# A change to a kernel

A Trainium2 kernel in raw Bass. Each change is traced through the code before it is run; then its result is given, and at the end why.

## The inputs

From the reference program:

~~~python
D_MODEL = 1024
BATCH = 1
SEQ = 512
DEPTH = 2
N_HEADS = 16
HEAD_DIM = 64
A_HEADS = 8
B_HEADS = 8
MOBA_BLOCK = 256
MOBA_TOPK = 3
MOBA_Q_CHUNK = 64
IDX_HEADS = 16
IDX_DIM = 64
DSA_TOPK_MAX = 256
DSA_Q_CHUNK = 128
DILATED_PATTERNS = ((128, 1), (512, 4), (2048, 16))
REL_BUCKETS = 32
REL_MAX_DIST = 128
D_FF = 2816
CONV_WIDTH = 3
RMS_EPS = 1e-6
DEPTH_2 = 1
CTX_LEN = 256
GRID_W = 64
BRANCH_WIDTH = 512
N_BRANCH = 3
A_KV_HEADS = 2
WINDOW = 128
B_KV_HEADS = 2
C_HEADS = 4
C_DK = 128
C_DV = 128
CHUNK = 64
BLOCK = 128
CONV_W = 3
ROPE_THETA = 10000.0
AXIS_ROPE_DIM = HEAD_DIM // 2
N_MOD = 6
EPS = 1e-6
NEG_BIG = -1e30
PROJ_SIZES = (A_HEADS * HEAD_DIM, A_KV_HEADS * HEAD_DIM, A_KV_HEADS * HEAD_DIM,
              B_HEADS * HEAD_DIM, B_KV_HEADS * HEAD_DIM, B_KV_HEADS * HEAD_DIM,
              C_HEADS * C_DK, C_HEADS * C_DK, C_HEADS * C_DK, C_HEADS * C_DV, C_HEADS * C_DV,
              N_BRANCH * D_MODEL)
PROJ_WIDTH = sum(PROJ_SIZES)
def setup_inputs(seed=0):
    out = dict(first_inputs(seed))
    for name, value in second_inputs(seed + 1).items():
        if name != "x":
            out[name + "_2"] = value
    return out
def setup_inputs(seed=0):
    import zlib
    import numpy as np
    out = dict(_drawn_inputs(seed))
    spreads = {}
    factors = {'idx_k_norm': 4.696,
     'attn_norm': 2.96,
     'final_norm': 2.809,
     'ctx_2': 4.4,
     'b_mod_2': 2.826,
     'norm_mix_2': 7.284,
     'norm_ffn_2': 9.971,
     'sink_a_2': 8.0,
     'qn_b_2': 8.0,
     'kn_b_2': 8.0,
     'gn_c_2': 8.0,
     'b_dw_2': 23.633}
    for name, (base, spread) in spreads.items():
        noise = np.random.default_rng([zlib.crc32(name.encode()), seed]).standard_normal(out[name].shape)
        drawn = base * np.exp(spread * noise) if base else spread * noise
        out[name] = jnp.asarray(drawn.astype(out[name].dtype))
    for name, factor in factors.items():
        out[name] = (out[name] * factor).astype(out[name].dtype)
    return out
~~~

## The kernel

This version passes the check below. Parts that the changes do not touch are left out, as marked.

~~~python
import math
from contextlib import ExitStack
import numpy as np
import concourse.bass as bass
from concourse import mybir
F = mybir.dt.float32
R = mybir.dt.float32r
U8 = mybir.dt.uint8
ALU = mybir.AluOpType
ACT = mybir.ActivationFunctionType
AX = mybir.AxisListType
S = 512
D = 1024
KD = 8
# ... lines 15 to 41 left out
def gate_unit(n):
    m, br = MERGE[n]
    return ("win", 32 + 8 * br + m)
def weight_units():
    out = []
    def block(up, down):
        for half in range(2):
            for j in range(HALF):
                n = half * HALF + j
                out.append((up, n))
                out.append((up, 22 + n))
# ... lines 53 to 59 stand in the diff
    out += [("wq1", 8 * i + p) for p in range(8) for i in range(2)]
    out += [("wo1", m) for m in range(16)]
    block("up1", "dn1")
    for n in [4, 5, 10, 11] + [0, 1, 2, 3] + [6, 7, 8, 9]:
        out.append(("win", n))
    out += [("win", n) for n in (12, 16, 24, 20, 28)]
    for h in range(5):
        out += [gate_unit(n) for n in range(*EARLY[h])]
        if 0 < h < 4:
            out += [("win", base + h) for base in (16, 20, 24, 12, 28)]
    for n, (m, br) in enumerate(MERGE):
        if n >= N_EARLY:
            out.append(gate_unit(n))
        out.append(("wbr", 8 * br + m))
# ... lines 74 to 80 stand in the diff
    KTS[f"wo{_l}"] = 4
class Signal:
    def __init__(self, sem):
        self.sem, self.n, self.value, self.counting = sem, 0, {}, True
    def up(self, step, by=1):
        self.n += by
        self.value[step] = self.n
        return self.sem, by
    def at(self, step):
        return self.sem, 0 if self.counting else self.value[step]
# ... lines 91 to 98 left out
        self.do, self.seen = do, {}
    def wait_ge(self, sem, value):
        if self.seen.get(id(sem), 0) < value:
            self.do.wait_ge(sem, value)
            self.seen[id(sem)] = value
# ... lines 104 to 107 left out
def build_in(nc, t, out, ctx):
    signals = []
    def signal(name):
        signals.append(Signal(ctx.enter_context(nc.semaphore(name))))
# ... lines 112 to 116 left out
    def sb(name, shape, dt=F, at=None):
        n = int(np.prod(shape[1:])) * (1 if dt == U8 else 4)
        n = (n + 63) // 64 * 64
        if at is None:
            off = top[0]
            top[0] += n
        else:
            off = at
        assert off + n <= nc.sbuf_usable_end, (name, off + n)
        return nc.alloc_sbuf_tensor_at(name, list(shape), dt, offset=off)
    psum = ctx.enter_context(nc.psum_tensor("psum", [128, 4096], F))
    ps = [psum[:, i * 1024:i * 1024 + 1024] for i in range(4)]
    bank = [psum[:, i * 512:i * 512 + 512] for i in range(8)]
# ... lines 130 to 154 left out
    hf = [sb(f"hf{i}", [128, S]) for i in range(2)]
# ... lines 156 to 170 left out
    mixL = sb("mixL", [128, 8, S], R)
    qk_at = top[0]
    qT = sb("qT", [128, 3, S])
    kT = sb("kT", [128, 3, S])
    kHr = sb("kHr", [128, 2, S], R, at=qk_at)
# ... lines 176 to 182 stand in the diff
    rsT = sb("rsT", [128, 4, 16])
    sco = [None] + [sb(f"sco{i}", [128, 128 * (i + 1)]) for i in range(1, 4)]
    m8 = sb("m8", [128, 8])
    qiS = [sb(f"qi{c}", [128, 2, 384], R, at=mix_at + 3072 * c) for c in range(8)]
    kiH, kiL = [sb(f"ki{x}", [128, S], R, at=mix_at + 24576 + 2048 * (x == "L")) for x in "HL"]
# ... lines 188 to 305 left out
    ident = C("ident")
# ... lines 307 to 313 left out
    w_hi, w_lo, gemm = signal("w_hi"), signal("w_lo"), signal("gemm")
    ev_a, ev_v = signal("ev_a"), signal("ev_v")
    eps_s, x_s, sq_s, ss_v, ss_p, tot = (signal(x) for x in ("eps_s", "x_s", "sq_s", "ss_v", "ss_p", "tot"))
    rs_ln, rs_s, hf_s, hh_s, hs_s, hl_v, hl_p = (
# ... lines 318 to 321 left out
    sc_mm, sc_rl, sc_acc, tk_s = signal("sc_mm"), signal("sc_rl"), signal("sc_acc"), signal("tk_s")
    vt_mm, vt_c = signal("vt_mm"), signal("vt_c")
    at_b = signal("at_b")
    at_s, at_bz, at_i, at_m, at_x, at_r, at_p, at_t, at_c, at_pv, at_fh, at_low = (
        signal("at_" + x) for x in ("s", "bz", "i", "m", "x", "r", "p", "t", "c", "pv", "fh", "low"))
    ah_p, qk_l = signal("ah_p"), signal("qk_l")
    up_s, rt_mm, rt_c = signal("up_s"), signal("rt_mm"), signal("rt_c")
# ... lines 329 to 345 left out
    at = {u: n for n, u in enumerate(units)}
# ... lines 347 to 370 left out
    def ac_high(ac, n):
        if n < len(units):
            ac.wait_ge(*d_raw[n % NR].at(n))
            if n in apart:
                ac.wait_ge(*gemm.at(at["wout", 0]))
            elif n >= NH:
                ac.wait_ge(*gemm.at(unit_before(n)))
            ac.do.activation(flat_of(wHb, n), flat_of(rawb, n), ACT.Copy).then_inc(*w_hi.up(n))
# ... lines 379 to 383 left out
    def pe_steps(pe, n, parts, group):
# ... lines 385 to 387 left out
        for k in range(kt):
# ... lines 389 to 395 left out
            if k == kt - 1:
                ins.then_inc(*gemm.up(n))
# ... lines 398 to 404 left out
    def norm_ready(pe, z, split):
        def ready(k):
            pe.wait_ge(*hl_v.at((z, k, 1) if z == "ffn2" else (z, k)))
# ... lines 408 to 431 left out
    def ac_scale(ac, z, n, to=rs):
# ... lines 433 to 437 left out
        ac.do.activation(to[:, :n], to[:, :n], ACT.Exp, scale=-0.5).then_inc(*rs_s.up(z))
# ... lines 439 to 454 left out
        ins = pe.do.matmul(bank[7][:, tokens(t)], C("ones"), ssum[:, tokens(t)], start=True, stop=k == 7)
# ... lines 456 to 460 left out
    def ac_half_scale(ac, z, t):
# ... lines 462 to 466 left out
        ac.do.activation(rs[:, tokens(t)], rs[:, tokens(t)], ACT.Exp, scale=-0.5).then_inc(*rs_s.up((z, t)))
    def pe_last_tiles(pe, z, key, ns, high, low, ready):
        for t in range(2):
            for m in (6, 7):
                n = ns[m - 6]
                if t == 0:
                    pe.wait_ge(*low_at(n))
                    pe.wait_ge(*x_s.at((key, m - 3)))
                elif m == 6:
                    pe.wait_ge(*x_s.at((key, 5)))
                else:
                    pe.wait_ge(*x_s.at((key, 6, 0)))
                part = (lambda k, t=t: high(k)[:, tokens(t)], lambda k, t=t: low(k)[:, tokens(t)],
                        bank[tile_banks[m, t]][:, tokens(t)], ready)
                last = size(n)[0] - 1
# ... lines 482 to 487 left out
    def ve_half_tile(ve, key, n, m, t, scale):
        ve.wait_ge(*(gemm.at(n) if t else half_a.at((key, m))))
        ve.wait_ge(*x_before(key, m))
        x_ = xt(m)[:, tokens(t)]
        ve.do.scalar_tensor_tensor(x_, bank[tile_banks[m, t]][:, tokens(t)], scale, x_, ALU.mult,
                                   ALU.add).then_inc(*x_s.up((key, m) if t else (key, m, 0)))
    def ve_half_norm(ve, k, t):
        if k >= 2:
            ve.wait_ge(*hl_v.at(("ffn2", k - 2, t)))
# ... lines 497 to 502 left out
    def ve_half_low(ve, k, t):
        ve.wait_ge(*hh_s.at(("ffn2", k, t)))
        ve.do.scalar_tensor_tensor(hL[:, k, tokens(t)], hf[k % 2][:, tokens(t)], shift_f(k),
                                   hH[:, k, tokens(t)].bitcast(F), ALU.add, ALU.subtract).then_inc(*hl_v.up(("ffn2", k, t)))
    def ac_gain(ac, z, k):
        ac.do.activation(hH[:, k, :], xt(k), ACT.Identity, scale=M(z, k, k + 1)).then_inc(*hh_s.up((z, k)))
    def ve_gain(ve, z, k):
        ve.wait_ge(*hh_s.at((z, k)))
        ve.do.scalar_tensor_tensor(hL[:, k, :], xt(k), M(z, k, k + 1), hH[:, k, :].bitcast(F), ALU.mult,
                                   ALU.subtract).then_inc(*hl_v.up((z, k)))
    def pe_factor(pe, layer):
        pe.wait_ge(*rs_s.at(f"attn{layer}"))
# ... lines 515 to 518 left out
    def ve_factor(ve, layer):
# ... lines 520 to 522 left out
        ve.do.tensor_copy(rsT[:].rearrange("p a b -> p (a b)"), bank[7][:, 0:64]).then_inc(*rt_c.up(layer))
# ... lines 524 to 552 left out
    def ac_begin(ac):
        ac.wait_ge(*d_raw[0].at(0))
        ac.do.activation(flat_of(wHb, 0)[:, 0:512], flat_of(rawb, 0)[:, 0:512], ACT.Copy).then_inc(*half_hi.up(0))
        ac.do.activation(flat_of(wHb, 0)[:, 512:1024], flat_of(rawb, 0)[:, 512:1024], ACT.Copy).then_inc(*w_hi.up(0))
# ... lines 557 to 590 left out
    class Unit:
        def __init__(self, layer, u, name, index, kind, c, half=0):
            self.layer, self.u, self.n, self.kind, self.c, self.half = layer, u, at[name, index], kind, c, half
            self.name, self.index = name, index
            self.bank = bank[u] if name == "we" and u < 2 else bank[2 + u % 2]
# ... lines 596 to 607 stand in the diff
    SPLIT = (0, 1)
    def q_half(p, low):
        n_ = 2 * (p % 3) + low
        a = 128 * (n_ % 3)
        return [q_rows[n_ // 3][:, b * N_SLOT + a:b * N_SLOT + a + 128] for b in range(4)]
# ... lines 613 to 623 left out
        return x.kind in ("q", "k") and x.layer in SPLIT
    def low_done(x):
        return ev_v.at(x.n) if x.layer else qk_l.at(x.n)
    def qkv(layer, kind, p):
        return next(x for x in fill[layer] if x.kind == kind and x.c == p)
    def evicted(x):
        if x.kind == "ki":
            return ev_v.at((x.n, "w"))
        if is_split(x):
# ... lines 633 to 665 stand in the diff
        for what, n in layer_order(a):
            if what == "ticks":
                for _ in range(n):
                    next(ticks)
            elif what == "half":
                next(steps)
            elif what == "index" and index is not None:
                index(n)
            elif what == "keep" and keep is not None:
                for _ in range(n):
                    next(keep, None)
        for rest in (ticks, steps):
# ... lines 678 to 688 stand in the diff
            return lambda k: mixH[:, 4 * half + k, :], lambda k: mixL[:, 4 * half + k, :], ready
        def values(x):
            g, H, L = x.c // 4, *(b[x.n % 3][:, :1024].rearrange("p (k o) -> p k o", k=2) for b in (wHb, wLb))
# ... lines 692 to 702 stand in the diff
                    ins = pe.do.matmul(o, hH[:, k, rows], L[:, kk, :], start=False, stop=k == KD - 1)
# ... lines 704 to 717 stand in the diff
            if x.u >= (2 if layer else 4):
                pe.wait_ge(*evicted(fill[layer][x.u - 2]))
            if x.kind == "wo":
                high, low, ready = mixed(x.half)
# ... lines 722 to 731 stand in the diff
                    pe_factor(pe, 0)
                if i == 3 and x.kind == "qi" and x.c == 5:
# ... lines 734 to 748 stand in the diff
                if i == 1 and x.u and is_split(before_):
                    full, high, _ = split_of(before_)
                    ac.wait_ge(*qk_s.at(before_.n))
# ... lines 752 to 759 stand in the diff
                ac.wait_ge(*gemm.at(x.n))
                for u in range(2):
                    r_ = slice(64 * u, 64 * u + 64)
                    ac.do.activation(turned(qiS[x.c][r_, u, :]), in_blocks(x.bank[r_, late]), ACT.Copy).then_inc(*ev_a.up((x.n, u)))
                if x.c == 1:
# ... lines 765 to 791 stand in the diff
    def ve_fill(ve, layer):
        for x in fill[layer]:
            for i in range(x.ticks):
                if i == 3 and x.u and layer and is_split(fill[layer][x.u - 1]):
                    y_ = fill[layer][x.u - 1]
                    full, high, low = split_of(y_)
                    ve.wait_ge(*qk_h.at(y_.n))
                    ve.do.tensor_tensor(low, full, high.bitcast(F), ALU.subtract).then_inc(*ev_v.up(y_.n))
                if i == x.ticks // 2 and x.u:
                    ve_low(ve, fill[layer][x.u - 1].n + 3)
                if i < x.ticks - 1:
                    yield
            if x.kind == "qi":
                for u in range(2):
                    r_, other = slice(64 * u, 64 * u + 64), slice(64 - 64 * u, 128 - 64 * u)
                    ve.wait_ge(*ev_a.at((x.n, u)))
                    ve.do.tensor_tensor(turned(qiS[x.c][other, u, :]), in_blocks(x.bank[r_, late]),
                                        turned(qiS[x.c][r_, u, :].bitcast(F)), ALU.subtract).then_inc(*ev_v.up((x.n, u) if u == 0 else x.n))
# ... lines 810 to 815 left out
            elif x.kind in ("q", "k"):
                ve.wait_ge(*gemm.at(x.n))
                ve.wait_ge(*rs_s.at(f"attn{layer}"))
                if is_split(x):
                    if x.c:
                        ve.wait_ge(*low_done(qkv(layer, x.kind, x.c - 1)))
# ... lines 822 to 829 left out
                if x.c >= 3:
                    ve.wait_ge(*at_s.at((attn[layer].key, 4 * (x.c - 3) + 3)))
                if x.kind == "q":
                    ve.do.scalar_tensor_tensor(turned(qT[:, x.c % 3, :]), in_blocks(x.bank), -0.125, in_blocks(rs[:]),
# ... lines 834 to 840 stand in the diff
                    ve_gain(ve, f"ffn{layer}", x.c - 1)
                ve_add(ve, (x.name, x.half), x.c, x.bank, x.n)
                if x.half and x.c == 7:
                    ve_gain(ve, f"ffn{layer}", 7)
            if x.u == len(fill[layer]) - 1:
                ve_low(ve, x.n + 3)
            yield
    def sp_fill(sp, layer):
        for x in fill[layer]:
            for i in range(x.ticks):
                if i == x.ticks // 2 and x.u:
                    sp_raw(sp, fill[layer][x.u - 1].n + 6)
                if i < x.ticks - 1:
                    yield
            if x.u == len(fill[layer]) - 1:
# ... lines 856 to 862 left out
    def pe_index_key(pe):
        pe.wait_ge(*ik_sq.at(0))
        pe.do.matmul(bank[6], C("blk"), sq[0][:], start=True, stop=True).then_inc(*ik_mm.up(0))
        pe.wait_ge(*ev_v.at((at["we", 0], "t")))
# ... lines 867 to 871 left out
    def ac_index_key(ac):
        ac.wait_ge(*ev_v.at((at["we", 0], "k2")))
# ... lines 874 to 876 left out
        ac.do.activation(ssum[:], bank[6], ACT.Ln, scale=1.0 / 64, bias=eps_t[:, 0:1]).then_inc(*ik_ln.up(0))
        ac.wait_ge(*ik_ln.at(0))
        ac.do.activation(ssum[:], ssum[:], ACT.Exp, scale=-0.5).then_inc(*ik_rs.up(0))
        ac.wait_ge(*ik_k.at(0))
        ac.do.activation(kiH[:], kiT, ACT.Copy).then_inc(*ik_h.up(0))
    def ve_index_factors(ve):
# ... lines 883 to 885 left out
        ve.wait_ge(*gemm.at(k))
        ve.do.tensor_tensor(kiT[0:64, :], bank[0][0:64, :], rs[0:64, :], ALU.mult).then_inc(*ev_v.up((k, "k")))
        ve.do.tensor_tensor(kiT[64:128, :], bank[0][0:64, :], rs[0:64, :], ALU.mult).then_inc(*ev_v.up((k, "k2")))
        ve.do.scalar_tensor_tensor(hf[0][64:80, :], bank[0][64:80, :], 0.25, rs[64:80, :], ALU.mult,
                                   ALU.mult).then_inc(*ev_v.up((k, "w")))
        ve.wait_ge(*ev_v.at((k, "w")))
        ve.do.tensor_tensor(turned(wit[64:80, :]), in_blocks(hf[0][64:80, :]), in_blocks(rs[64:80, :]),
                            ALU.mult).then_inc(*ev_v.up((k, "t")))
    def ve_index_key(ve):
        ve.wait_ge(*ik_rs.at(0))
        ve.wait_ge(*ev_v.at((at["we", 0], "k2")))
# ... lines 897 to 912 left out
    def pe_index(pe, n):
        i, c, W = index_item(n)
        pe.wait_ge(*ik_l.at(0))
        pe.wait_ge(*ev_v.at(at["we", 1 + c]))
        if n >= 3:
            pe.wait_ge(*sc_rl.at(n - 3))
        elif n == 0:
            pe.wait_ge(*ik_w.at(0))
        elif n == 1:
            pe.wait_ge(*ik_ln.at(0))
            pe.wait_ge(*rt_c.at(0))
        else:
            pe.wait_ge(*ev_v.at((at["we", 0], "t")))
            pe.wait_ge(*ev_v.at(at["we", 1]))
# ... lines 927 to 931 left out
    def ac_index(ac, n):
# ... lines 933 to 936 left out
        ac.do.activation(rl[:, n % 2, :, :W], ps[index_bank(n) // 2].rearrange("p (u n) -> p u n", u=2)[:, :, :W], ACT.Relu,
                         scale=0.125).then_inc(*sc_rl.up(n))
    def ve_index(ve, n):
        i, c, W = index_item(n)
        ve.wait_ge(*sc_rl.at(n))
# ... lines 942 to 994 left out
    def pe_wide_turn(pe, s, n):
# ... lines 996 to 998 left out
        else:
            pe.wait_ge(*ev_a.at(unit2("q", 0, 0)))
# ... lines 1001 to 1005 left out
    def pe_wide(pe):
        for s in range(wide_n + 2):
            if s < wide_n:
# ... lines 1009 to 1011 left out
                else:
                    pe.wait_ge(*ev_a.at(unit2("q", 0, 2)))
# ... lines 1014 to 1017 left out
                else:
                    pe.wait_ge(*ev_a.at((at["win", 4], "ctx")))
# ... lines 1020 to 1032 left out
            for q in (s - 3, s - 2) if s % 2 and s > 1 else ():
# ... lines 1034 to 1038 left out
                pe.wait_ge(*ev_a.at(unit2("q", 1, 0)))
# ... lines 1040 to 1042 left out
                for k in range(nb):
                    for u in range(2):
                        c0 = 64 * u
                        ins = pe.do.matmul(bank[7][c0:c0 + 64, 128 * i:128 * i + 128], v_rows(g, parts[u][k])[:, c0:c0 + 64],
                                           PUs[q % 2][(u * nb + k) // 4][:, (u * nb + k) % 4, :], start=k == 0, stop=k == nb - 1)
                ins.then_inc(*at_pv.up(("wide", q)))
# ... lines 1049 to 1056 left out
    def ac_wide_turn(ac, s, n):
# ... lines 1058 to 1060 left out
        if s > 1:
            ac.wait_ge(*at_pv.at(("wide", s - 2)))
        elif s:
            ac.wait_ge(*d_x[1].at("park"))
        ac.do.activation(PUs[s % 2][n][:, 0:w_, :], bank[5 + k % 2][:, :128 * w_].rearrange("p (e n) -> p e n", n=128),
                         ACT.Copy).then_inc(*at_c.up(("wide", s, n)))
    def ac_wide(ac):
        for s in range(wide_n + 2):
# ... lines 1069 to 1090 left out
            if s >= 2 and (s - 2) % 4 == 3:
                q = s - 2
                g, c, _ = wide_at(q)
                ac.wait_ge(*at_pv.at(("wide", q)))
# ... lines 1095 to 1097 left out
                ac.do.activation(mixed2[:, 4 * g + c, :], bank[7], ACT.Copy).then_inc(*at_fh.up(("wide", q // 4)))
# ... lines 1099 to 1158 left out
    attn = (E0, C1)
    def shared(a, s):
        return () if a.layer else (0, 1) if s < 16 else (1,)
    def pe_pairs(pe, a):
        for s in range(35):
# ... lines 1164 to 1173 stand in the diff
                    pe.wait_ge(*at_c.at((a.key, s - 2)))
                pe.wait_ge(*low_done(qkv(a.layer, "q", p)))
                pe.wait_ge(*low_done(qkv(a.layer, "k", p)))
                for q in these:
                    i = a.block_of(q)
                    for n_, (low, high) in enumerate(((0, kHr), (1, kHr), (0, kLr)) if a.layer in SPLIT else ()):
# ... lines 1180 to 1190 left out
            if (p := a.end_of(s - 2)) is not None:
                if p >= 1:
                    pe.wait_ge(*at_low.at((a.key, p - 1)))
                values_ready(pe, a.layer, p)
                pe.wait_ge(*at_c.at((a.key, s - 2)))
# ... lines 1196 to 1202 stand in the diff
            if 1 <= s <= 32:
                q = s - 1
                for u in range(2):
                    pe.wait_ge(*(ah_p if u in shared(a, q) else at_p).at((a.key, q, u)))
# ... lines 1207 to 1210 left out
                for u in range(2):
                    for b in range(a.block_of(q) + 1):
                        ins = pe.do.transpose(a.turns_of(q)[:, u, b, :], Pr[:, q % 2, u, b * 128:b * 128 + 128], ident)
                ins.then_inc(*at_t.up((a.key, q)))
            yield
    def ac_pairs(ac, a):
        for s in range(35):
# ... lines 1218 to 1228 left out
            if (p := a.end_of(s - 2)) is not None:
                ac.wait_ge(*at_pv.at((a.key, p)))
                ac.do.activation(in_blocks(mixH[:, p, :]), turned(bank[7]), ACT.Copy).then_inc(*at_fh.up((a.key, p)))
            if 1 <= s <= 32:
# ... lines 1233 to 1235 left out
                if q % 4 == 0 and q:
                    ac.wait_ge(*at_pv.at((a.key, q // 4 - 1)))
                ac.do.activation(PT[:, :, 0:i + 1, i * 128:i * 128 + 128],
                                 a.turns_of(q), ACT.Copy).then_inc(*at_c.up((a.key, q)))
            if s < 32 and a.layer == 0:
                i = a.block_of(s)
                ac.wait_ge(*at_r.at((a.key, s)))
                for u in shared(a, s):
                    h = 2 * (s // 4) + u
                    p_ = Pr[:, s % 2, u, :128 * (i + 1)]
                    ac.do.activation(p_, p_, ACT.Identity, scale=den[:, h:h + 1, i]).then_inc(*ah_p.up((a.key, s, u)))
# ... lines 1247 to 1304 left out
    def ve_toeplitz(ve, a):
        def bias(h, i, s, u):
            if is_masked(a, s):
                ve.wait_ge(*at_bz.at((a.key, s, u)))
                return sq[u][:, :128 * (i + 1)]
# ... lines 1310 to 1317 stand in the diff
            po.do.tensor_tensor(low, full, high.bitcast(F), ALU.subtract).then_inc(*qk_l.up(x.n))
    def po_masked(po, a):
        steps = [s for s in range(32) if is_masked(a, s)]
        for p in range(5):
# ... lines 1322 to 1328 stand in the diff
                h = 2 * (s // 4) + u
                po.wait_ge(*d_tm[h % 4].at((a.key, h)))
                po.wait_ge(*tk_s.at(i))
                if k:
# ... lines 1333 to 1337 left out
    def ac_last_total(ac, z):
        ac.wait_ge(*tot.at({"ffn0": "attn0", "attn1": "ffn0", "ffn1": "attn1", "ctx": "ffn1", "end1": "ctx",
# ... lines 1340 to 1352 left out
    def ve_add(ve, key, m, b, n):
        ve.wait_ge(*gemm.at(n))
        ve.wait_ge(*x_before(key, m))
        ve.do.tensor_tensor(xt(m), b, xt(m), ALU.add).then_inc(*x_s.up((key, m)))
    def po_squares(po, z, m, n=S):
        last = {"ffn2": 5, "final": 5}.get(z, KD - 1)
# ... lines 1359 to 1373 left out
    def ve_mods(ve, layer, these):
        for u in these:
            W_ = mbuf[u % 4]
            ve.wait_ge(*d_mod[u % 4].at(u))
            for r_ in range(mod_rows(u)):
                ve.wait_ge(*mo_c.at((layer, r_)))
                last = r_ == mod_rows(u) - 1
# ... lines 1381 to 1403 left out
    def ffn_free(lane, layer):
        if layer == 0:
            lane.wait_ge(*gemm.at(at["wo0", 15]))
            lane.wait_ge(*at_pv.at(("E0", 7)))
            lane.wait_ge(*at_low.at(("E0", 7)))
            lane.wait_ge(*at_bz.at(("E0", 30, 1)))
        elif layer == 1:
            lane.wait_ge(*gemm.at(at["wo1", 15]))
            lane.wait_ge(*at_pv.at(("C1", 7)))
            lane.wait_ge(*at_low.at(("C1", 7)))
        else:
            lane.wait_ge(*gemm.at(at["wout", 7]))
            lane.wait_ge(*m_l.at(7))
            lane.wait_ge(*x_s.at(("wout", 7)))
    def pe_ffn(pe, layer):
        up, down, z = f"up{layer}", f"dn{layer}", normed[layer]
        if layer < 2:
            pe.wait_ge(*at_low.at((attn[layer].key, 7)))
        else:
            pe_first_units(pe)
        for half in range(2):
            for j in range(HALF):
                n = half * HALF + j
                for what, u, b in (("v", n, j % 2), ("g", 22 + n, 2 + j % 2)):
# ... lines 1428 to 1434 left out
                    elif layer == 2:
                        pe.wait_ge(*x_s.at(("wout", 7)))
                    elif what == "v":
                        pe.wait_ge(*at_m.at((attn[layer].key, 31, 1)))
                    else:
                        pe.wait_ge(*x_s.at(((f"wo{layer}", 1), 7)))
# ... lines 1441 to 1445 left out
            for m in range(8):
                if layer == 2 and half == 1 and m >= 6:
                    continue
                if m >= 3:
                    pe.wait_ge(*x_s.at(((down, half), m - 3)))
                elif half == 1:
                    pe.wait_ge(*x_s.at(((down, 0), (6, 7, 5)[m])))
                else:
                    pe.wait_ge(*(x_s.at(("wout", (6, 7, 5)[m])) if layer == 2 else at_low.at((attn[layer].key, 7))))
# ... lines 1455 to 1470 left out
    def pe_end_sums(pe):
        pe.wait_ge(*x_s.at((("dn1", 1), 5)))
# ... lines 1473 to 1479 left out
    def pe_first_units(pe):
# ... lines 1481 to 1484 left out
        def part(b, t):
            return (lambda k: hH[:, k, tokens(t)], lambda k: hL[:, k, tokens(t)], bank[b][:, tokens(t)],
                    lambda k: pe.wait_ge(*hl_v.at(("ffn2", k, t))))
# ... lines 1488 to 1499 left out
    def ac_ffn(ac, layer):
        up, down, z = f"up{layer}", f"dn{layer}", normed[layer]
# ... lines 1502 to 1505 left out
        else:
            ac_half_scale(ac, z, 0)
            ac.wait_ge(*x_s.at(("wout", 6)))
            ac_half_square(ac, z, 6, 1)
            for k in range(KD):
                ac_half_high(ac, k, 0)
                if k == 2:
                    ac.wait_ge(*x_s.at(("wout", 7)))
# ... lines 1514 to 1518 left out
        for half in range(2):
            for j in range(HALF):
                n = half * HALF + j
                q = j % 2
                for what, u, b, dst in (("v", n, q, cv), ("g", 22 + n, 2 + q, cg_)):
                    if at[up, u] + 3 not in apart:
                        ac_high(ac, at[up, u] + 3)
                    if layer < 2:
                        ac.wait_ge(*up_s.at((layer, n, what)))
                    else:
                        ac.wait_ge(*gemm.at(at[up, u]))
# ... lines 1530 to 1542 left out
                if half == 1:
                    ac.wait_ge(*gemm.at(at[down, 7]))
                ac.do.activation(gH[:, j, :], sg[q][:], ACT.Copy).then_inc(*gh_s.up((layer, n)))
# ... lines 1546 to 1557 left out
            for m in range(8):
                if layer == 2 and half == 1 and m >= 6:
                    ac.wait_ge(*x_s.at(((down, 1), m, 0)))
# ... lines 1561 to 1566 left out
                if half == 1:
                    ac.wait_ge(*x_s.at(((down, 1), m)))
                    if layer == 1:
                        gain = M("final", m, m + 1)
                        if m == 0:
                            ac.wait_ge(*cv_v.at((1, 21, "g")))
                            ac.do.activation(ssum_g[:], xt(m), ACT.Square, scale=gain).then_inc(*sg2.up(m))
                        elif m < 7:
# ... lines 1575 to 1578 left out
                            ac.do.activation(hf[0][:], xt(m), ACT.Square, scale=gain).then_inc(*sg2.up(m))
                    if m == 0:
                        ac_last_total(ac, onward[layer])
                    if layer == 0:
                        ac.wait_ge(*gemm.at(at["up0", 43]))
# ... lines 1584 to 1593 left out
    def ve_ffn(ve, layer, scale=None):
        up, down, z = f"up{layer}", f"dn{layer}", normed[layer]
# ... lines 1596 to 1615 left out
        for half in range(2):
            for j in range(HALF):
                n = half * HALF + j
                q = j % 2
                for what, u, b, dst in (("v", n, q, cv), ("g", 22 + n, 2 + q, cg_)):
                    d, of_ = dst[q], bank[b]
                    if layer < 2:
                        of_ = scaled[what]
                        ve.wait_ge(*gemm.at(at[up, u]))
                        if n:
                            ve.wait_ge(*cv_v.at((layer, n - 1, what)))
                        ve.do.tensor_tensor(of_[:], bank[b], rs[:], ALU.mult).then_inc(*up_s.up((layer, n, what)))
# ... lines 1628 to 1671 left out
                    ve.do.scalar_tensor_tensor(hf[0][:], xt(7), sc1[:, 57:58], xt(7), ALU.mult, ALU.mult).then_inc(*sgv.up("last"))
# ... lines 1673 to 1716 left out
        up, down = f"up{layer}", f"dn{layer}"
# ... lines 1718 to 1816 left out
        ac.do.activation(factor, b, ACT.Ln, scale=1.0 / 64, bias=eps_t[:, 0:1]).then_inc(*hn_ln.up(key))
# ... lines 1818 to 1820 left out
        ac.do.activation(factor, factor, ACT.Exp, scale=-0.5).then_inc(*hn_rs.up(key))
# ... lines 1822 to 1826 left out
    def pe_tile(pe, n, part, k, last=False, tell=None):
# ... lines 1828 to 1832 left out
        ins = pe.do.matmul(o, L[:, k, :], high(k), start=False, stop=k == kt - 1)
# ... lines 1834 to 1902 left out
        ac.do.activation(qtmp[c], bank[b], ACT.Copy, scale=(-0.125, 1.0)[g]).then_inc(*ev_a.up(n))
# ... lines 1904 to 1983 left out
        for key in ropes2:
# ... lines 1985 to 2064 left out
    def g_order():
        out_ = [("ticks", 0, 2), ("sc", 0, 0), ("fa", 0, 1), ("fb", 0, 0), ("ticks", 0, 2), ("fv", 0, 1), ("sc", 0, 1),
# ... lines 2067 to 2105 left out
        return bank[1] if gate_of[n] in (0, 2, 4, 5, 6, 7, 9, 11) else bank[0]
# ... lines 2107 to 2123 left out
        return ev_a.at(n if what in "qsg" else (n, "ctx"))
# ... lines 2125 to 2201 left out
    def ticks(gens, make, lane, h, n):
# ... lines 2203 to 2287 left out
    def ac_to_end(ac, h, d):
# ... lines 2289 to 2292 left out
        last = (767, 512)[d]
        ac.do.activation(kd[d][:, 384:640], prefix(d, 512, 768), ACT.Exp, scale=-1.0, bias=prefix(d, last, last + 1))
        for i in range(3):
            a = 128 * (i + d)
            last = a + (127, 0)[d]
# ... lines 2298 to 2543 left out
        steps = [pe_steps(pe, at["wout", m], [(tiles(mH), lambda k: mLs[k][:], bank[4 + m], lambda k: pe.wait_ge(*m_l.at(k)))], 1)
                 for m in range(2)]
# ... lines 2546 to 2555 left out
            pe_unit(pe, at["wout", m], (tiles(mH), lambda k: mLs[k][:], bank[4 + m % 3], lambda k: pe.wait_ge(*m_l.at(k))))
# ... lines 2557 to 2561 left out
    def ac_merge(ac):
        for n, (m, br) in enumerate(MERGE):
            z = n % 2
            if n >= N_EARLY:
                ac_high(ac, at[gate_unit(n)] + 3)
                ac.wait_ge(*gemm.at(at[gate_unit(n)]))
# ... lines 2568 to 2584 left out
        for m in range(6):
            ac_high(ac, at["wout", m] + 3)
            ac.wait_ge(*x_s.at(("wout", m)))
# ... lines 2588 to 2590 left out
        for m in (6, 7):
            ac_high(ac, at["wout", m] + 3)
            ac.wait_ge(*x_s.at(("wout", m, 0)))
            ac_half_square(ac, "ffn2", m, 0)
        ac_high(ac, at["up2", 23])
    def ve_merge(ve):
        ve.wait_ge(*g_o.at(3))
        for n, (m, br) in enumerate(MERGE):
# ... lines 2599 to 2603 left out
            ve.wait_ge(*gemm.at(at["wbr", 8 * br + m]))
# ... lines 2605 to 2622 left out
        for m in range(6):
            n = at["wout", m]
            ve.wait_ge(*gemm.at(n))
            ve.wait_ge(*x_before("wout", m))
            ve.do.scalar_tensor_tensor(xt(m), bank[4 + m % 3], modT[:, 16 + m, 0:1], xt(m), ALU.mult,
                                       ALU.add).then_inc(*x_s.up(("wout", m)))
# ... lines 2629 to 2636 left out
        ve_half_tile(ve, "wout", at["wout", m], m, t, modT[:, 16 + m, 0:1])
# ... lines 2638 to 2686 left out
    def scalar_program(ac):
# ... lines 2688 to 2701 left out
        for m in (6, 7):
            ac.wait_ge(*x_s.at((("dn2", 1), m)))
            ac_half_square(ac, "final", m, 1)
            for k in range(7) if m == 6 else (7,):
                ac.wait_ge(*sq_s.at(("final", k, 1) if k >= 6 else ("final", k)))
                x_ = xt(k)[:, tokens(1)]
                ac.do.activation(x_, x_, ACT.Copy, scale=M("final2", k, k + 1)).then_inc(*fin_g.up(k))
# ... lines 2709 to 2836 left out
def pack(w, kt=None):
    K, N = w.shape
    return np.ascontiguousarray(w.reshape(K // 128, 128, N // 128, 128).transpose(2, 1, 0, 3)).reshape(
        N // 128, 128, K)
def cols(v):
    return v.reshape(-1, 128).T
def lay(i):
# ... lines 2844 to 2860 left out
    put("idxk", np.tile(g["idx_k_norm"].reshape(64), 2)[:, None])
    put("qn", np.tile(g["qn_b_2"].reshape(64), 2)[:, None])
    put("kn", np.tile(g["kn_b_2"].reshape(64), 2)[:, None])
    put("gn", g["gn_c_2"].reshape(128, 1))
    put("sink", np.broadcast_to(g["sink_a_2"].reshape(1, 8), (128, 8)))
    o["smalls"] = sm
    o["xT"] = np.ascontiguousarray(g["x"][0].T.reshape(8, 128, S).transpose(1, 0, 2))
# ... lines 2868 to 2875 stand in the diff
    for l in range(2):
        o[f"wo{l}"] = np.concatenate([pack(g["w_o"][l][:512]), pack(g["w_o"][l][512:])], 0)
        o[f"up{l}"] = pack(g["w_up"][l])
        o[f"dn{l}"] = np.concatenate([pack(g["w_down"][l][:1408]), pack(g["w_down"][l][1408:])], 0)
    o["wmod"] = np.ascontiguousarray(g["w_mod_2"][0].T).reshape(48, 128, 1024)
    o["cvec"] = np.stack([g["c_2"].reshape(D), g["c_ctx_2"].reshape(D)], 0)
    wi = g["w_in_2"][0]
    perm = np.concatenate([np.arange(h * 64, h * 64 + 64) for c in range(4) for h in (c, c + 4)])
    aq, bq = wi[:, :512][:, perm], wi[:, 768:1280][:, perm]
    o["win"] = pack(np.concatenate([aq, wi[:, 512:768], bq, wi[:, 1280:]], 1))
    wb = g["w_branch_2"][0]
    o["wbr"] = np.concatenate([pack(wb[0][perm]), pack(wb[1][perm]), pack(wb[2])], 0)
    o["wout"] = pack(g["w_out_2"][0])
    o["up2"] = pack(g["w_up_2"][0])
    o["dn2"] = np.concatenate([pack(g["w_down_2"][0][:1408]), pack(g["w_down_2"][0][1408:])], 0)
# ... lines 2891 to 2905 left out
~~~

## The check

Each version is built for the chip and then run in the instruction-level simulator with its race detector on. The run must end, and the outputs must be finite and agree with the reference within bounds. A version can fail by a data race, a semaphore race, a deadlock, NaN or inf, wrong values, a read of memory that it has not written, or a refusal by the build. The simulator fills memory that was never written with NaN and refuses most reads of bytes that still belong to an earlier tile. The race detector takes semaphore waits and drains, with what follows from them, as order. Queue order serves between TensorE's matmuls and transposes, except in the row-tile case below; on another engine it does not order a compute instruction's write after an earlier compute instruction's read, whatever the distance. It also counts as data races, when nothing orders them, two engines on one PSUM bank and 32-partition quadrant, reads included; two matmuls from different row tiles of one tiling mode into one bank and quadrant; and two Pool instructions in which different Q7 cores both read or both write the same 16 partitions, the cores being counted from each operand's start partition. A wait on an engine's compute instruction covers its earlier compute instructions. Most reads of SBUF or PSUM bytes last written under another tensor's name are refused, padding included.

## Change 1, to the kernel above

~~~diff
--- before.py
+++ after.py
@@ -53,7 +53,9 @@
             for m in range(8):
                 out.append((down, half * 8 + m))
     out += [("we", n) for n in range(9)]
-    out += [("we", 9 + (p // 4) * 12 + 4 * i + p % 4) for p in range(8) for i in range(3)]
+    out += [("we", 9 + 2 * p + i) for p in range(2) for i in range(2)]
+    out += [("wv0", n) for n in range(8)]
+    out += [("we", 9 + 2 * p + i) for p in range(2, 8) for i in range(2)]
     out += [("wo0", m) for m in range(16)]
     block("up0", "dn0")
     out += [("wv1", n) for n in range(8)]
@@ -74,7 +76,7 @@
     out += [("wout", m) for m in range(8)]
     block("up2", "dn2")
     return out
-KTS = {"we": 8, "wq1": 8, "wv1": 8, "win": 8, "wbr": 4, "wout": 8}
+KTS = {"we": 8, "wq1": 8, "wv0": 8, "wv1": 8, "win": 8, "wbr": 4, "wout": 8}
 for _l in range(3):
     KTS[f"up{_l}"] = 8
     KTS[f"dn{_l}"] = HALF
@@ -176,7 +178,6 @@
     kLr = sb("kLr", [128, 2, S], R, at=qk_at + 4096)
     qk_full = [sb(f"qk{i}", [128, S], at=qk_at + 8192 + 2048 * i) for i in range(2)]
     q_rows = [sb(f"qr{i}", [128, 4 * N_SLOT], R, at=tails[4 * i]) for i in range(2)]
-    vR = sb("vR", [128, 3, 4, 128])
     vAll = sb("vAll", [128, 8, 4, 128], at=mix_at + 16384)
     kiT = Sp[:, 1, :]
     wiR = sb("wiR", [128, 4, 16])
@@ -596,12 +597,12 @@
             self.ticks = KTS[name]
     def layer_units(layer):
         names = [("we", 0, "ki", 0)] + [("we", 1 + c, "qi", c) for c in range(8)] if layer == 0 else []
-        if layer:
-            names += [("wv1", n, "V", n) for n in range(8)]
+        made = [("wv1", n, "V", n) if layer else ("wv0", n, "V", n) for n in range(8)]
         for p in range(8):
-            for i, kind in enumerate("qk" if layer else "qkv"):
-                names.append(("we", 9 + (p // 4) * 12 + 4 * i + p % 4, kind, p) if layer == 0 else
-                             ("wq1", 8 * i + p, kind, p))
+            if p == (0 if layer else 2):
+                names += made
+            for i, kind in enumerate("qk"):
+                names.append(("wq1", 8 * i + p, kind, p) if layer else ("we", 9 + 2 * p + i, kind, p))
         names += [(f"wo{layer}", 8 * half + m, "wo", m, half) for half in range(2) for m in range(8)]
         return [Unit(layer, u, *x) for u, x in enumerate(names)]
     fill = [layer_units(layer) for layer in range(2)]
@@ -633,33 +634,29 @@
             return qk_s.at(x.n)
         if x.kind in ("q", "k", "qi"):
             return ev_v.at(x.n)
-        if x.kind == "v":
-            return vt_c.at((x.layer, x.c))
         if x.kind == "V":
-            return vt_c.at((1, 0, 2 + x.u % 2))
+            return vt_c.at((x.layer, 0, 2 + x.u % 2))
         if x.kind == "wo":
             return x_s.at(((x.name, x.half), x.c))
         return ev_a.at(x.n)
     def value_bank(g, t):
         return bank[(0, 1, 2, 3, 4, 5, 6, 0)[4 * g + t]]
     def values_ready(lane, layer, p):
-        lane.wait_ge(*vt_c.at((1, p // 4, 3) if layer else (0, p)))
-    def value_rows(layer, p, b):
-        return vAll[:, p, b, :] if layer else vR[:, p % 3, b, :]
+        lane.wait_ge(*vt_c.at((layer, p // 4, 3)))
     def layer_order(a):
         if a.layer == 1:
-            out_ = [("ticks", 64 + 22)]
+            out_ = [("ticks", 64 + 20)]
             per = [(2, 2)] * 28 + [(2, 1)] * 6 + [(0, 0)]
-            last = 8 + 32
+            last = 10 + 32
         else:
             out_ = [("ticks", 58)]
             for n in range(24):
                 out_ += [("ticks", 1), ("index", n), ("ticks", 1)]
-            out_.append(("ticks", 2))
-            per = [(4, 3)] * 8 + [(3, 3)] * 16 + [(2, 2)] * 6 + [(2, 1)] * 2 + [(1, 1)] * 2 + [(0, 0)]
-            last = 2 + 32
+            out_ += [("ticks", 3), ("keep", 1)] * 21 + [("ticks", 3)]
+            per = [(2, 2), (2, 1)] * 14 + [(2, 1)] * 6 + [(0, 0)]
+            last = 8 + 32
         for s, (n, m) in enumerate(per):
-            keep = [("keep", 2 if s < 2 else 3)] if a.layer == 0 and s < 18 else []
+            keep = [("keep", 2)] if a.layer == 0 and s < 15 else []
             out_ += [("half", s), ("ticks", n), ("half", s)] + keep + [("ticks", m)]
         return out_ + [("ticks", last)]
     def follow(a, ticks, steps, index=None, keep=None):
@@ -678,11 +675,6 @@
             for _ in rest:
                 raise AssertionError("a layer's order is short")
     def pe_fill(pe, layer):
-        def turn(x):
-            pe.wait_ge(*ev_a.at(x.n))
-            for i in range(4):
-                ins = pe.do.transpose(x.bank[:, i * 128:i * 128 + 128], hf[x.c % 2][:, i * 128:i * 128 + 128], ident)
-            ins.then_inc(*vt_mm.up((layer, x.c)))
         def mixed(half):
             def ready(k):
                 pe.wait_ge(*at_low.at((attn[layer].key, 4 * half + k)))
@@ -692,11 +684,14 @@
             pe.wait_ge(*low_at(x.n))
             for kk in range(2):
                 k = 2 * (x.c % 4) + kk
-                pe.wait_ge(*hl_v.at(("attn1", k)))
+                pe.wait_ge(*hl_v.at((f"attn{layer}", k)))
                 for t_ in range(4):
-                    if k == 0:
-                        pe.wait_ge(*((up_s.at((0, 21, "g")) if g == 0 else x_s.at((("dn0", 1), 7)) if t_ < 3 else
-                                      vt_c.at((1, 0, 0)))))
+                    if k == 0 and g and t_ == 3:
+                        pe.wait_ge(*vt_c.at((layer, 0, 0)))
+                    elif k == 0 and layer:
+                        pe.wait_ge(*(x_s.at((("dn0", 1), 7)) if g else up_s.at((0, 21, "g"))))
+                    elif k == 0:
+                        pe.wait_ge(*(sc_rl.at(23) if g or t_ < 2 else evicted(qkv(0, "kq"[t_ - 2], 1))))
                     o, rows = value_bank(g, t_), slice(128 * t_, 128 * t_ + 128)
                     pe.do.matmul(o, hH[:, k, rows], H[:, kk, :], start=k == 0, stop=False)
                     pe.do.matmul(o, hL[:, k, rows], H[:, kk, :], start=False, stop=False)
@@ -704,14 +699,14 @@
                     if kk and t_ == 3:
                         ins.then_inc(*gemm.up(x.n))
                     elif k == KD - 1:
-                        ins.then_inc(*vt_mm.up((1, g, t_)))
+                        ins.then_inc(*vt_mm.up((layer, g, t_)))
                     yield
         for x in fill[layer]:
             if x.kind == "V":
                 for i, _ in enumerate(values(x)):
-                    if i == 1 and x.u == 1:
+                    if i == 1 and layer and x.u == 1:
                         pe_total(pe, "attn1", S)
-                    if i == 2 and x.u == 2:
+                    if i == 2 and layer and x.u == 2:
                         pe_factor(pe, 1)
                     yield
                 continue
@@ -722,10 +717,7 @@
                 part = (high, low, x.bank, ready)
             else:
                 part = late_part(pe, x.bank) if x.kind == "qi" else h_part(pe, f"attn{layer}", x.bank)
-            before_ = fill[layer][x.u - 1] if x.u else x
             for i, _ in enumerate(pe_steps(pe, x.n, [part], 1)):
-                if i == (1 if x.kind == "wo" else 3) and before_.kind == "v":
-                    turn(before_)
                 if i == 5 and x.kind == "qi" and x.c == 1:
                     pe_first_norm(pe)
                 if i == 5 and x.kind == "qi" and x.c == 2:
@@ -734,15 +726,6 @@
                     pe_index_key(pe)
                 yield
     def ac_fill(ac, layer):
-        def turn(x):
-            ac.wait_ge(*vt_mm.at((layer, x.c)))
-            if x.c >= 3:
-                ac.wait_ge(*at_pv.at((attn[layer].key, x.c - 3)))
-            ac.wait_ge(*rt_c.at(layer))
-            for b in range(4):
-                ins = ac.do.activation(vR[:, x.c % 3, b, :], x.bank[:, b * 128:b * 128 + 128], ACT.Identity,
-                                       scale=rsT[:, b, 0:1])
-            ins.then_inc(*vt_c.up((layer, x.c)))
         for x in fill[layer]:
             before_ = fill[layer][x.u - 1] if x.u else x
             for i in range(x.ticks):
@@ -752,8 +735,6 @@
                     if before_.c >= (2 if before_.kind == "k" else 3):
                         ac.wait_ge(*at_s.at((attn[layer].key, 4 * (before_.c - (2 if before_.kind == "k" else 3)) + 3)))
                     ac.do.activation(high, full, ACT.Copy).then_inc(*qk_h.up(before_.n))
-                if i == (1 if x.kind == "wo" else 3) and before_.kind == "v":
-                    turn(before_)
                 if i < x.ticks - 1:
                     yield
             if x.kind == "qi":
@@ -765,27 +746,20 @@
                     ac_scale(ac, "attn0", S)
                 elif x.c == 4:
                     ac_index_key(ac)
-            elif x.kind == "v":
-                ac.wait_ge(*gemm.at(x.n))
-                if x.c >= 2:
-                    ac.wait_ge(*vt_mm.at((layer, x.c - 2)))
-                elif x.c == 0 and layer == 0:
-                    ac.wait_ge(*ev_v.at((at["we", 0], "w")))
-                ac.do.activation(hf[x.c % 2][:], x.bank, ACT.Copy).then_inc(*ev_a.up(x.n))
             ac_high(ac, x.n + 3)
             if x.kind == "V" and x.c % 4 == 3:
                 g = x.c // 4
-                ac.wait_ge(*rt_c.at(1))
+                ac.wait_ge(*rt_c.at(layer))
                 for t_ in range(4):
-                    ac.wait_ge(*(vt_mm.at((1, g, t_)) if t_ < 3 else gemm.at(x.n)))
+                    ac.wait_ge(*(vt_mm.at((layer, g, t_)) if t_ < 3 else gemm.at(x.n)))
                     ac.do.activation(vAll[:, 4 * g:4 * g + 4, t_, :], value_bank(g, t_).rearrange("p (c d) -> p c d", c=4),
-                                     ACT.Identity, scale=rsT[:, t_, 0:1]).then_inc(*vt_c.up((1, g, t_)))
+                                     ACT.Identity, scale=rsT[:, t_, 0:1]).then_inc(*vt_c.up((layer, g, t_)))
             if x.kind == "wo" and x.half == 1:
                 z = f"ffn{layer}"
                 ac.wait_ge(*x_s.at(((x.name, 1), x.c)))
                 if x.c == 0:
                     ac_last_total(ac, z)
-                    ac.wait_ge(*gemm.at(qkv(layer, "k" if layer else "v", 7).n))
+                    ac.wait_ge(*gemm.at(qkv(layer, "k", 7).n))
                 ac_gain(ac, z, x.c)
                 ac_square(ac, z, x.c, xt(x.c))
             yield
@@ -834,7 +808,7 @@
                                                ALU.mult, ALU.mult).then_inc(*ev_v.up(x.n))
                 else:
                     ve.do.tensor_tensor(kT[:, x.c % 3, :], x.bank, rs[:], ALU.mult).then_inc(*ev_v.up(x.n))
-            elif x.kind == "V" and x.u == 2:
+            elif x.kind == "V" and layer and x.u == 2:
                 ve_factor(ve, 1)
             elif x.kind == "wo":
                 if x.half and x.c:
@@ -1164,10 +1138,8 @@
             if s < 32 and s % 4 < 2:
                 p = s // 4
                 these = (s, s + 1) if s % 4 == 0 else (s + 1, s + 2)
-                if s == 0 and a.layer == 0:
-                    pe.wait_ge(*sc_rl.at(23))
-                elif s == 0:
-                    values_ready(pe, 1, 7)
+                if s == 0:
+                    values_ready(pe, a.layer, 7)
                 if s:
                     pe.wait_ge(*at_m.at((a.key, s - 1, 1)))
                 if s and s % 4 == 0:
@@ -1196,7 +1168,7 @@
                 for b in range(4):
                     for u in range(2):
                         c0 = 64 * u
-                        ins = pe.do.matmul(bank[7][c0:c0 + 64, 128 * b:], value_rows(a.layer, p, b)[:, c0:c0 + 64],
+                        ins = pe.do.matmul(bank[7][c0:c0 + 64, 128 * b:], vAll[:, p, b, c0:c0 + 64],
                                            PT[:, u, b, 128 * b:], start=b == 0, stop=b == 3)
                 ins.then_inc(*at_pv.up((a.key, p)))
             yield
@@ -1310,8 +1282,8 @@
             ve.wait_ge(*d_tm[h % 4].at((a.key, h)))
             return tm[h % 4][:, 384 - 128 * i:512]
         return bias
-    def po_lows(po, a, p):
-        for kind in "qk":
+    def po_lows(po, a, p, kinds="qk"):
+        for kind in kinds:
             x = qkv(a.layer, kind, p)
             full, high, low = split_of(x)
             po.wait_ge(*qk_h.at(x.n))
@@ -1322,7 +1294,9 @@
             po_lows(po, a, p)
         for k, s in enumerate(steps):
             if s % 4 == 1 and s // 4 < 7:
-                po_lows(po, a, s // 4 + 1)
+                po_lows(po, a, s // 4 + 1, "q")
+            elif s % 4 == 0 and s > 16:
+                po_lows(po, a, s // 4, "k")
             i = a.block_of(s)
             W = 128 * (i + 1)
             for u in range(2):
@@ -2868,8 +2842,12 @@
     o["ctxT"] = np.ascontiguousarray(g["ctx_2"][0].T.reshape(8, 128, CTX).transpose(1, 0, 2))
     o["rel"] = np.concatenate([g["rel_bias"], g["rel_bias"]], 1)
     we = g["w_in_even"][0]
+    heads = np.concatenate([we[:, a:a + 128] for c in range(8) for a in
+                            ((c // 4) * 1536 + 128 * (c % 4), (c // 4) * 1536 + 512 + 128 * (c % 4))], 1)
     o["we"] = np.concatenate([pack(np.concatenate([we[:, 4096:4176], np.zeros((D, 48), np.float32)], 1)),
-                              pack(we[:, 3072:4096]), pack(we[:, :3072])], 0)
+                              pack(we[:, 3072:4096]), pack(heads)], 0)
+    values = np.concatenate([we[:, 1024:1536], we[:, 2560:3072]], 1)
+    o["wv0"] = np.ascontiguousarray(values.reshape(4, 2, 128, 2, 512).transpose(3, 0, 2, 1, 4)).reshape(8, 128, 1024)
     wq = g["w_in_odd"][0]
     o["wq1"] = pack(wq[:, :2048])
     o["wv1"] = np.ascontiguousarray(wq[:, 2048:].reshape(4, 2, 128, 2, 512).transpose(3, 0, 2, 1, 4)).reshape(8, 128, 1024)
~~~

### Trace

1. The diff, in order.
   - `weight_units`: the layer-0 stream becomes `we` 0..8, then `we` 9..12 (q0, k0, q1, k1), `wv0` 0..7, then `we` 13..24.
   - `KTS` gains `wv0` = 8. Tensor `vR` goes.
   - `layer_units`: layer 0 gets 8 "V" units before pair 2.
   - `evicted`, `values_ready`: vt_c keys now carry the layer. `value_rows` is removed.
   - `layer_order`: new tick counts, and "keep" entries ahead of the pairs.
   - `pe_fill`, `ac_fill`: `turn` is removed. `values` gets layer-0 waits on banks 0..6. The vAll evictions take the layer.
   - `ve_fill`: `ve_factor(ve, 1)` only on layer 1.
   - `pe_pairs`: the s == 0 wait becomes `values_ready(pe, a.layer, 7)`, and P·V reads `vAll`.
   - `po_lows`: q and k are split over steps.
   - Host packing: `heads` and `wv0`.

2. Unit numbers in layer 0. u = 0 is ki, u = 1..8 are qi, u = 9..12 are q0, k0, q1, k1, u = 13..20 are V, u = 21..32 are q2..k7, and u = 33..48 are wo. Ticks: 33 units × 8 = 264, and 16 wo × 4 = 64, so 328. The order gives 58 + 48 + (21 × 3 + 3 = 66) + (14 × 7 + 6 × 3 = 116) + 40 = 328. The assertion "a layer's order is short" stays quiet. The old order also summed to 58 + 48 + 2 + 186 + 34 = 328 over 264 + 64, which shows that no tick is consumed outside `follow`.

3. Layer 1: 64 + 20 ticks, then 28 × 4 + 6 × 3 = 130, then 42, in all 256. Its units give 8 × 8 + 16 × 8 + 64 = 256. The sum closes.

4. Host packing. For c = 0, `heads` takes columns 0..127 (q) and 512..639 (k), so after pack its tiles are q0, k0, q1, k1 and so on, matching index 9 + 2p + i. For c = 4 the base is 1536. Values are 1024..1535 and 2560..3071, the two g halves, laid out like `wv1`. The indices agree.

5. Does V overwrite unread results in banks 2 and 3? q1 has u = 11, bank 3; k1 has u = 12, bank 2. `evicted(qkv(0, "kq"[t_ - 2], 1))` gives k1 for t_ = 2 (bank 2) and q1 for t_ = 3 (bank 3). That line closes it; q0 and k0 were covered by `evicted(fill[layer][x.u - 2])`.

6. Banks 0, 1 and 4..6 are shared with the index scores. `pe_index` lets n reuse the banks of n - 3. Its n == 1 case waits on ik_ln (bank 6) and rt_c (bank 7), and its last case on units in banks 0 and 1. So residue 2 uses banks 0 and 1, and index 23 (23 mod 3 = 2) does too. V's g = 0, t_ = 0 goes to bank 0, so the new wait `sc_rl.at(23) if g or t_ < 2` is the right guard for the data. Its place on the TensorE queue must now be counted.

7. TensorE order in `layer_order(E0)`: `[("ticks", 58)]`, then for each n `("ticks", 1), ("index", n), ("ticks", 1)`.
   - n = 0: tick 59, index 0, tick 60.
   - n = 12: tick 83, index 12, tick 84.
   - n = 23: tick 59 + 46 = 105, index 23, tick 106.
   The units ahead of V take 13 × 8 = 104 ticks. Tick 104 emits the last step of k1, so tick 105 resumes `pe_fill` in the first V unit and runs to the first `yield` in `values`.

8. What does tick 105 emit? With x.c = 0, kk = 0, k = 0, g = 0, t_ = 0 and layer 0, the first condition (`g and t_ == 3`) is false, and so is the second (`layer`). The third issues `pe.wait_ge(*sc_rl.at(23))`, followed by three matmuls and the yield. This happens before `index(23)` is called.

9. Who satisfies that wait? `ac_index` for n = 23 increments with `.then_inc(*sc_rl.up(n))` on an ACTIVATE whose input is the score bank pair of index 23. Those scores come from TensorE's `pe_index` for n = 23, emitted after tick 105 and therefore after the wait on the same instruction stream. The architecture page of the Trainium skill gives each engine its own instruction stream and program counter, so TensorE stands at a wait whose producer lies behind it.

10. Could the value be reached otherwise? `Signal.up` adds one per call, and `at(23)` is the total after step 23, so earlier ReLUs fall one short. Could the wait be dropped by the `seen` test? `seen` holds only waits already made: `pe_index` waits at most `sc_rl.at(n - 3)`, which is `at(19)` for index 22, the last before tick 105. The wait is emitted.

11. Could the tick position be off by one? The body of `pe_steps` is partly left out, but step 2 fixes 8 yields per `we` unit, and V's first emission precedes its first yield however `pe_steps` places its own. The call that binds `index` for TensorE is not printed; `follow` hands it the same n in list order. In the old code the wait on `sc_rl.at(23)` stood at s = 0 of the pairs, after all 24 index items, so this ordering is new.

12. Remaining places.
   - vAll lies at mix_at + 16384, over qiS[5..7] and kiH/kiL. It is written by evictions that follow V matmuls, themselves behind sc_rl 23, so the readers of those bytes are past.
   - Bank 0 for g = 1, t_ = 3 waits on `vt_c.at((layer, 0, 0))`, which closes it.
   - `po_lows`: pairs 0..4 go first; s = 17, 21, 25 make q 5, 6, 7, and s = 20, 24, 28 make k 5, 6, 7. `at_bz.at(("E0", 30, 1))` in `ffn_free` as the final masked step suggests that s % 4 == 3 is the unmasked block, so these steps exist.

13. Weighing: the ordering of steps 7 to 10 does not depend on timing. TensorE waits at tick 105 for a ReLU of scores that it would compute only afterwards, and the other engines then stall behind it. No race or wrong value found comes ahead of it. The forecast is a hang in layer 0; the only reservation is the unprinted binding of `index`.

Verdict before the run: it deadlocks (chance of passing: 5 in 100).

### Result

The version deadlocked.

~~~text
DeadlockException: Deadlock detected!
simulate(): machine quiescent with 47 timeline(s) still parked — deadlock:
  core 0 I-13963: parked on SemWait { wait: SyncWait { sync_type: semaphore, id: 167, ant_name: Some("sc_rl"), wait_mode: sem_ge_imm, wait_value: Some(24), wait_reg: None }, receive_overhead_ns: 11 }
  core 0 I-1658: parked on SemWait { wait: SyncWait { sync_type: semaphore, id: 167, ant_name: Some("sc_rl"), wait_mode: sem_ge_imm, wait_value: Some(24), wait_reg: None }, receive_overhead_ns: 29 }
~~~

## Trying a fix

Steps 7 to 10 found this fault: both printed parked waits ask `sc_rl` for 24, the total of index 23, which TensorE awaits at tick 105. A repair has to emit index 23 by tick 104; moving the index sequence one tick earlier keeps the bank guard.

~~~diff
--- before.py
+++ after.py
@@ -650,8 +650,8 @@
             last = 10 + 32
         else:
-            out_ = [("ticks", 58)]
+            out_ = [("ticks", 57)]
             for n in range(24):
                 out_ += [("ticks", 1), ("index", n), ("ticks", 1)]
-            out_ += [("ticks", 3), ("keep", 1)] * 21 + [("ticks", 3)]
+            out_ += [("ticks", 4), ("keep", 1)] + [("ticks", 3), ("keep", 1)] * 20 + [("ticks", 3)]
             per = [(2, 2), (2, 1)] * 14 + [(2, 1)] * 6 + [(0, 0)]
             last = 8 + 32
~~~

Index n now follows tick 58 + 2n, so index 23 follows tick 104 and precedes the first V matmul. The moved tick keeps the sum at 328 and the pairs at tick 172. Index 0 still comes after the qi unit ending at tick 56, and an index 7 needing qi 7 would follow tick 72, its last. The main risk is a race or late dependency in the new value path that the deadlock hid. Chance of passing: 80 in 100.

The patched version passed the check.

The pass confirms that emitting index 23 after tick 104 is enough in the simulator; the patched version was not run on a chip. The patch cures the fault: both bank guards stay, and the moved tick keeps the sum at 328. It moves every index item one tick earlier, with the spacing between items unchanged, although only index 23 had to move. Dropping only the tick ahead of index 23 and giving it back after the loop was another place (not run). Nor did a repair have to emit index 23 by tick 104: starting the V units later would also put the wait behind index 23 (not run). The forecast's case of index 7 rests on the left-out `index_item`. The two changed lines were only run together.

## Why change 1 failed

A wait can be met only if nothing that its producer needs stands behind it on the waiting engine's own stream. The rule comes from the code and from the Trainium skill's architecture page: each engine has its own instruction stream. A chip would be harmed as well: the skill's hang page lists unsatisfiable semaphore waits as a cause of hangs (not run). In the kernel before the change this wait stood at `s == 0` of `pe_pairs`, after all the index items.

The trace in hindsight. Steps 7 and 8 decided it, and step 10's count holds as well.

Left-out lines carried part of several steps, among them 6, 11 and 12. Step 6 inferred the index banks from waits, step 11 took the binding of `index` as given, and step 12 guessed the unmasked block from `at_bz.at(("E0", 30, 1))`. The result settles step 11's doubt about the position of the wait. That the patched version, which differs only in `layer_order`, passed supports the remaining checks of steps 2 to 5 and 12 in the simulator.

To carry over. When a change moves a semaphore wait, or the work that it depends on, in an interleaved instruction order, count the position of the wait and of its producer's inputs on the same engine's stream: a wait emitted before work that it depends on in that same stream can never be met.
